# Order of projection jobs against the RG-LRU steps in the shared engine plan

A Trainium2 kernel in raw Bass, reviewed for correctness before it was run.

## The reference

~~~python
import math
import jax, jax.numpy as jnp
from jax import lax
import numpy as np
D_MODEL = 1024
BATCH = 1
SEQ = 1024
DEPTH = 1
CTX_LEN = 256
GRID_W = 64
D_MIX = D_MODEL
D_LRU = D_MIX // 2
LRU_BLOCKS = 8
LRU_BLOCK_W = D_LRU // LRU_BLOCKS
CONV_W = 4
LRU_C = 8.0
GLA_HEADS = 4
D_GLA_V = D_MIX - D_LRU
D_GLA_K = D_GLA_V // 2
GLA_DK = D_GLA_K // GLA_HEADS
GLA_DV = D_GLA_V // GLA_HEADS
GATE_RANK = 16
GATE_TAU = 16.0
GLA_CHUNK = 64
N_EXPERTS = 32
TOP_K = 4
D_EXPERT = D_MODEL
SWIGLU_LIMIT = 7.0
SWIGLU_ALPHA = 1.702
MOE_BLOCK = 128
N_MOD = 6
DEEPNORM_ALPHA = (2.0 * DEPTH) ** 0.25
DEEPNORM_BETA = (8.0 * DEPTH) ** -0.25
LN_EPS = 1e-5
RMS_EPS = 1e-6
SPLIT_SIZES = (D_LRU, D_LRU, D_GLA_K, D_GLA_K, D_GLA_V, D_GLA_V, GATE_RANK)
D_IN = sum(SPLIT_SIZES)
SPLIT_POINTS = tuple(sum(SPLIT_SIZES[:i + 1]) for i in range(len(SPLIT_SIZES) - 1))
kernel_name = "hymba_rglru_gla_moe_dit_layer"
f32 = jnp.float32
def layer_norm(x, g, b):
    xf = x.astype(f32)
    mu = xf.mean(-1, keepdims=True)
    var = jnp.square(xf - mu).mean(-1, keepdims=True)
    return ((xf - mu) * lax.rsqrt(var + LN_EPS) * g.astype(f32) + b.astype(f32)).astype(x.dtype)
def ada_mod(cvec, w, b):
    m = jax.nn.silu(cvec) @ w + b
    return jnp.split(m[..., None, :], N_MOD, axis=-1)
def modulate(x, shift, scale):
    return x * (1.0 + scale) + shift
def centred_dwconv(u, w, b):
    pad_l = CONV_W // 2
    pad_r = CONV_W - 1 - pad_l
    L = u.shape[-2]
    up = jnp.pad(u, [(0, 0)] * (u.ndim - 2) + [(pad_l, pad_r), (0, 0)])
    out = b
    for tap in range(CONV_W):
        out = out + up[..., tap:tap + L, :] * w[tap]
    return out
def to_col_major(t, rows):
    B_, L, C = t.shape
    return t.reshape(B_, rows, GRID_W, C).transpose(0, 2, 1, 3).reshape(B_, L, C)
def from_col_major(t, rows):
    B_, L, C = t.shape
    return t.reshape(B_, GRID_W, rows, C).transpose(0, 2, 1, 3).reshape(B_, L, C)
def _linear_combine(left, right):
    a_l, b_l = left
    a_r, b_r = right
    return a_l * a_r, a_r * b_l + b_r
def rglru_scan(u, h0, w_a, b_a, w_x, b_x, lam):
    B_, L, _ = u.shape
    ub = u.reshape(B_, L, LRU_BLOCKS, LRU_BLOCK_W)
    r = jax.nn.sigmoid(jnp.einsum('blnc,ncd->blnd', ub, w_a).reshape(B_, L, D_LRU) + b_a)
    i = jax.nn.sigmoid(jnp.einsum('blnc,ncd->blnd', ub, w_x).reshape(B_, L, D_LRU) + b_x)
    log_a = (-LRU_C * jax.nn.softplus(-lam.astype(f32))) * r.astype(f32)
    a = jnp.exp(log_a)
    b = jnp.sqrt(-jnp.expm1(2.0 * log_a)) * (i * u).astype(f32)
    b = b.at[:, 0].add(a[:, 0] * h0)
    _, h = lax.associative_scan(_linear_combine, (a, b), axis=1)
    return h
def gla_chunked(q, k, v, log_alpha, s0):
    B_, H, L, _ = q.shape
    n = L // GLA_CHUNK
    def chunks(t):
        return t.astype(f32).reshape(B_, H, n, GLA_CHUNK, t.shape[-1])
    qc, kc, vc, lac = chunks(q), chunks(k), chunks(v), chunks(log_alpha)
    bcum = jnp.cumsum(lac, axis=-2)
    btot = bcum[..., -1:, :]
    q_dec = qc * jnp.exp(bcum)
    k_dec = kc * jnp.exp(-bcum)
    k_end = kc * jnp.exp(btot - bcum)
    mask = jnp.tril(jnp.ones((GLA_CHUNK, GLA_CHUNK), dtype=bool))
    scores = jnp.where(mask, jnp.einsum('bhnik,bhnjk->bhnij', q_dec, k_dec), 0.0)
    o_intra = jnp.einsum('bhnij,bhnjv->bhniv', scores, vc)
    chunk_kv = jnp.einsum('bhnjk,bhnjv->bhnkv', k_end, vc)
    decay_tot = jnp.exp(btot[..., 0, :])
    def step(s, inp):
        dec, kv = inp
        return dec[..., None] * s + kv, s
    s_final, s_starts = lax.scan(step, s0, (jnp.moveaxis(decay_tot, 2, 0), jnp.moveaxis(chunk_kv, 2, 0)))
    s_starts = jnp.moveaxis(s_starts, 0, 2)
    o_inter = jnp.einsum('bhnik,bhnkv->bhniv', q_dec, s_starts)
    o = (o_intra + o_inter).reshape(B_, H, L, GLA_DV)
    return o, s_final
def mix_stream(u, rows, lru_init, gla_init, w_in, conv_w, conv_b, lru_wa, lru_ba, lru_wx, lru_bx,
               lru_lam, gla_wa, gla_ba):
    B_, L, _ = u.shape
    proj = u @ w_in
    x_lru, gate_lru, q, k, v, g, a_low = jnp.split(proj, SPLIT_POINTS, axis=-1)
    if rows is None:
        x_lru = centred_dwconv(x_lru, conv_w, conv_b)
    else:
        x_lru = centred_dwconv(x_lru.reshape(B_, rows, GRID_W, D_LRU), conv_w, conv_b).reshape(B_, L, D_LRU)
        q, k, v, a_low = (to_col_major(t, rows) for t in (q, k, v, a_low))
    def heads(t):
        return t.reshape(B_, L, GLA_HEADS, -1).transpose(0, 2, 1, 3)
    qh = heads(q) * (GLA_DK ** -0.5)
    kh = heads(k)
    vh = heads(v)
    lru_states, gla_states, h_dirs, o_dirs = [], [], [], []
    for d in range(2):
        xs = x_lru if d == 0 else jnp.flip(x_lru, 1)
        h = rglru_scan(xs, lru_init[d], lru_wa[d], lru_ba[d], lru_wx[d], lru_bx[d], lru_lam[d])
        lru_states.append(h[:, -1])
        h_dirs.append(h if d == 0 else jnp.flip(h, 1))
        la = heads(jax.nn.log_sigmoid((a_low @ gla_wa[d] + gla_ba[d]).astype(f32)) / GATE_TAU)
        seqs = (qh, kh, vh, la) if d == 0 else tuple(jnp.flip(t, 2) for t in (qh, kh, vh, la))
        o, s = gla_chunked(*seqs, gla_init[d])
        gla_states.append(s)
        o_dirs.append(o if d == 0 else jnp.flip(o, 2))
    h_lru = h_dirs[0] + h_dirs[1]
    o_gla = (o_dirs[0] + o_dirs[1]).transpose(0, 2, 1, 3).reshape(B_, L, D_GLA_V)
    if rows is not None:
        o_gla = from_col_major(o_gla, rows)
    return (h_lru, gate_lru, o_gla, g), jnp.stack(lru_states), jnp.stack(gla_states)
def merge_heads(h_lru, gate_lru, o_gla, g, gla_norm_g, w_out):
    y_lru = h_lru * jax.nn.gelu(gate_lru.astype(f32))
    B_, L, _ = o_gla.shape
    oh = o_gla.reshape(B_, L, GLA_HEADS, GLA_DV)
    oh = oh * lax.rsqrt(jnp.mean(jnp.square(oh), -1, keepdims=True) + RMS_EPS)
    y_gla = oh.reshape(B_, L, D_GLA_V) * gla_norm_g.astype(f32) * jax.nn.silu(g.astype(f32))
    y = jnp.concatenate([y_lru, y_gla], axis=-1).astype(w_out.dtype)
    return y @ w_out
def moe_ffn(h, w_router, b_router, w_gate, b_gate, w_up, b_up, w_down, b_down):
    B_, L, D = h.shape
    xt = h.reshape(-1, D)
    T = xt.shape[0]
    logits = (xt @ w_router + b_router).astype(f32)
    top_v, top_i = lax.top_k(logits, TOP_K)
    top_w = jax.nn.softmax(top_v, axis=-1)
    n_assign = T * TOP_K
    expert_flat = top_i.reshape(-1)
    token_flat = jnp.arange(n_assign, dtype=jnp.int32) // TOP_K
    w_flat = top_w.reshape(-1)
    order = jnp.argsort(expert_flat)
    e_sorted = expert_flat[order]
    counts = jnp.bincount(expert_flat, length=N_EXPERTS)
    starts = jnp.cumsum(counts) - counts
    padded = (counts + MOE_BLOCK - 1) // MOE_BLOCK * MOE_BLOCK
    pad_ends = jnp.cumsum(padded)
    pad_starts = pad_ends - padded
    rank = jnp.arange(n_assign, dtype=jnp.int32) - starts[e_sorted]
    dest = pad_starts[e_sorted] + rank
    n_blocks = -(-(n_assign + N_EXPERTS * (MOE_BLOCK - 1)) // MOE_BLOCK)
    n_rows = n_blocks * MOE_BLOCK
    row_token = jnp.zeros((n_rows,), jnp.int32).at[dest].set(token_flat[order])
    row_weight = jnp.zeros((n_rows,), f32).at[dest].set(w_flat[order])
    block_expert = jnp.minimum(
        jnp.searchsorted(pad_ends, jnp.arange(n_blocks, dtype=jnp.int32) * MOE_BLOCK, side='right'),
        N_EXPERTS - 1)
    def expert_block(args):
        tok, e = args
        xb = xt[tok]
        gate = jnp.minimum(xb @ w_gate[e] + b_gate[e], SWIGLU_LIMIT)
        up = jnp.clip(xb @ w_up[e] + b_up[e], -SWIGLU_LIMIT, SWIGLU_LIMIT)
        act = (up + 1.0) * gate * jax.nn.sigmoid(SWIGLU_ALPHA * gate)
        return act @ w_down[e] + b_down[e]
    y_rows = lax.map(expert_block, (row_token.reshape(n_blocks, MOE_BLOCK), block_expert))
    y_rows = y_rows.reshape(n_rows, D) * row_weight[:, None].astype(y_rows.dtype)
    y = jnp.zeros_like(xt).at[row_token].add(y_rows.astype(xt.dtype))
    return y.reshape(B_, L, D)
def setup_inputs(seed: int = 0) -> dict:
    key = jax.random.key(seed)
    ks = jax.random.split(key, 32)
    nrm = lambda k, shape, s: jax.random.normal(k, shape, f32) * s
    a_init = jax.random.uniform(ks[13], (DEPTH, 2, D_LRU), f32, 0.9, 0.999)
    root = a_init ** (1.0 / LRU_C)
    lru_lam = jnp.log(root) - jnp.log1p(-root)
    return {
        "x": nrm(ks[0], (BATCH, SEQ, D_MODEL), 1.0),
        "c": nrm(ks[1], (BATCH, D_MODEL), 1.0),
        "ctx": nrm(ks[2], (BATCH, CTX_LEN, D_MODEL), 1.0),
        "c_ctx": nrm(ks[3], (D_MODEL,), 1.0),
        "w_ada": nrm(ks[4], (DEPTH, D_MODEL, N_MOD * D_MODEL), 0.5 * D_MODEL ** -0.5),
        "b_ada": nrm(ks[5], (DEPTH, N_MOD * D_MODEL), 0.02),
        "w_in": nrm(ks[6], (DEPTH, D_MODEL, D_IN), D_MODEL ** -0.5),
        "conv_w": nrm(ks[7], (DEPTH, CONV_W, D_LRU), CONV_W ** -0.5),
        "conv_b": nrm(ks[8], (DEPTH, D_LRU), 0.02),
        "lru_wa": nrm(ks[9], (DEPTH, 2, LRU_BLOCKS, LRU_BLOCK_W, LRU_BLOCK_W), LRU_BLOCK_W ** -0.5),
        "lru_ba": nrm(ks[10], (DEPTH, 2, D_LRU), 0.02),
        "lru_wx": nrm(ks[11], (DEPTH, 2, LRU_BLOCKS, LRU_BLOCK_W, LRU_BLOCK_W), LRU_BLOCK_W ** -0.5),
        "lru_bx": nrm(ks[12], (DEPTH, 2, D_LRU), 0.02),
        "lru_lam": lru_lam,
        "gla_wa": nrm(ks[14], (DEPTH, 2, GATE_RANK, D_GLA_K), GATE_RANK ** -0.5),
        "gla_ba": nrm(ks[15], (DEPTH, 2, D_GLA_K), 0.1),
        "gla_norm_g": 1.0 + nrm(ks[16], (DEPTH, D_GLA_V), 0.02),
        "w_out": nrm(ks[17], (DEPTH, D_MIX, D_MODEL), DEEPNORM_BETA * D_MIX ** -0.5),
        "ln1_g": 1.0 + nrm(ks[18], (DEPTH, D_MODEL), 0.02),
        "ln1_b": nrm(ks[19], (DEPTH, D_MODEL), 0.02),
        "w_router": nrm(ks[20], (DEPTH, D_MODEL, N_EXPERTS), D_MODEL ** -0.5),
        "b_router": nrm(ks[21], (DEPTH, N_EXPERTS), 0.01),
        "w_gate": nrm(ks[22], (DEPTH, N_EXPERTS, D_MODEL, D_EXPERT), D_MODEL ** -0.5),
        "b_gate": nrm(ks[23], (DEPTH, N_EXPERTS, D_EXPERT), 0.02),
        "w_up": nrm(ks[24], (DEPTH, N_EXPERTS, D_MODEL, D_EXPERT), D_MODEL ** -0.5),
        "b_up": nrm(ks[25], (DEPTH, N_EXPERTS, D_EXPERT), 0.02),
        "w_down": nrm(ks[26], (DEPTH, N_EXPERTS, D_EXPERT, D_MODEL), DEEPNORM_BETA * D_EXPERT ** -0.5),
        "b_down": nrm(ks[27], (DEPTH, N_EXPERTS, D_MODEL), 0.02),
        "ln2_g": 1.0 + nrm(ks[28], (DEPTH, D_MODEL), 0.02),
        "ln2_b": nrm(ks[29], (DEPTH, D_MODEL), 0.02),
    }
def reference(x, c, ctx, c_ctx, w_ada, b_ada, w_in, conv_w, conv_b, lru_wa, lru_ba, lru_wx, lru_bx,
              lru_lam, gla_wa, gla_ba, gla_norm_g, w_out, ln1_g, ln1_b, w_router, b_router, w_gate,
              b_gate, w_up, b_up, w_down, b_down, ln2_g, ln2_b):
    B_ = x.shape[0]
    rows = x.shape[1] // GRID_W
    zero_lru = jnp.zeros((2, B_, D_LRU), f32)
    zero_gla = jnp.zeros((2, B_, GLA_HEADS, GLA_DK, GLA_DV), f32)
    for l in range(DEPTH):
        sh1, sc1, g1, sh2, sc2, g2 = ada_mod(c, w_ada[l], b_ada[l])
        sh1c, sc1c, g1c, sh2c, sc2c, g2c = ada_mod(c_ctx[None], w_ada[l], b_ada[l])
        mix_params = (w_in[l], conv_w[l], conv_b[l], lru_wa[l], lru_ba[l], lru_wx[l], lru_bx[l],
                      lru_lam[l], gla_wa[l], gla_ba[l])
        raw_ctx, lru_ctx_state, gla_ctx_state = mix_stream(
            modulate(ctx, sh1c, sc1c), None, zero_lru, zero_gla, *mix_params)
        raw_lat, _, _ = mix_stream(
            modulate(x, sh1, sc1), rows, lru_ctx_state, gla_ctx_state, *mix_params)
        y = merge_heads(*raw_lat, gla_norm_g[l], w_out[l])
        x = layer_norm(DEEPNORM_ALPHA * x + g1 * y, ln1_g[l], ln1_b[l])
        moe_params = (w_router[l], b_router[l], w_gate[l], b_gate[l], w_up[l], b_up[l], w_down[l], b_down[l])
        x = layer_norm(DEEPNORM_ALPHA * x + g2 * moe_ffn(modulate(x, sh2, sc2), *moe_params),
                       ln2_g[l], ln2_b[l])
        if l < DEPTH - 1:
            y_c = merge_heads(*raw_ctx, gla_norm_g[l], w_out[l])
            ctx = layer_norm(DEEPNORM_ALPHA * ctx + g1c * y_c, ln1_g[l], ln1_b[l])
            ctx = layer_norm(DEEPNORM_ALPHA * ctx + g2c * moe_ffn(modulate(ctx, sh2c, sc2c), *moe_params),
                             ln2_g[l], ln2_b[l])
    return x
_drawn_inputs = setup_inputs
def setup_inputs(seed=0):
    import zlib
    import numpy as np
    out = dict(_drawn_inputs(seed))
    spreads = {}
    factors = {'ctx': 4.037,
     'conv_b': 3.101,
     'lru_ba': 64.0,
     'lru_bx': 119.883,
     'gla_wa': 4.223,
     'gla_ba': 8.0,
     'gla_norm_g': 37.414,
     'b_router': 32.773,
     'b_gate': 31.714,
     'b_up': 43.958,
     'b_down': 8.0,
     'ln2_g': 7.34,
     'ln2_b': 21.507}
    for name, (base, spread) in spreads.items():
        noise = np.random.default_rng([zlib.crc32(name.encode()), seed]).standard_normal(out[name].shape)
        drawn = base * np.exp(spread * noise) if base else spread * noise
        out[name] = __import__('jax').numpy.asarray(drawn.astype(out[name].dtype))
    for name, factor in factors.items():
        out[name] = (out[name] * factor).astype(out[name].dtype)
    return out
~~~

## The kernel before

This version passed the check below.

Parts that the change does not touch are left out, as marked.

~~~python
import math
from contextlib import ExitStack
import concourse.bass as bass
from concourse import mybir
ALU = mybir.AluOpType
ACT = mybir.ActivationFunctionType
AX_X = mybir.AxisListType.X
F32 = mybir.dt.float32
I32 = mybir.dt.int32
U32 = mybir.dt.uint32
P = 128
BANK = 512
ds = bass.ds
class Chain:
    def __init__(self, eng, sem):
        self.eng, self.sem, self.n = eng, sem, 0
    def link(self, ins):
        self.n += 1
        ins.then_inc(self.sem, 1)
        self.eng.wait_ge(self.sem, self.n)
def layer(nc, x, c, ctx, c_ctx, w_ada, b_ada, w_in, conv_w, conv_b, lru_wa, lru_ba, lru_wx, lru_bx,
          lru_lam, gla_wa, gla_ba, gla_norm_g, w_out, ln1_g, ln1_b, w_router, b_router, w_gate,
          b_gate, w_up, b_up, w_down, b_down, ln2_g, ln2_b, out):
    SEQ, D = x.shape[1], x.shape[2]
    CTX = ctx.shape[1]
    L = SEQ + CTX
    GRID_W = 64
    ROWS = SEQ // GRID_W
    KD = D // P
    NT, NTC = SEQ // P, CTX // P
    D_LRU = conv_w.shape[2]
    JL = D_LRU // P
    DK, DV = 64, 128
    HEADS = (D - D_LRU) // DV
    PAIRS = HEADS // 2
    RANK = gla_wa.shape[2]
    CH = 64
    NCH, NCHC = SEQ // CH, CTX // CH
    NE, TOPK = w_router.shape[2], 4
    ALPHA = 2.0 ** 0.25
    LN_EPS, RMS_EPS = 1e-5, 1e-6
    LIMIT, SWIGLU = 7.0, 1.702
    HT, QR = 64, 32
    QW = D // 4
    MAXJ = NE - 1 + SEQ * TOPK // P
    OUTER, INNER = 16, 4
    assert OUTER * INNER >= MAXJ + 1
    JOBS = OUTER * INNER
    JW = JOBS + 4
    GUP, DNP = 8, 4
    NC = 8
    J_TYP, J_ORD, J_E, J_FIRST, J_LIVE, J_NJ, J_STORED, J_THREE = range(8)
    TROWS = OUTER * INNER + 4
    NOTOKEN = 1 << 20
    segs_all = [(0, 512), (512, 1024), (1024, L)]
    segs_lat = segs_all[:2]
    h2_dram = nc.dram_tensor("h2_rows", [SEQ, D], F32).ap()
    acc_dram = nc.dram_tensor("stream_rows", [SEQ, D], F32).ap()
    tab_dram = nc.dram_tensor("job_table", [P, NC], I32).ap()
    ctxs = ExitStack()
    with ctxs:
        def sb(name, shape, dt=F32):
            return ctxs.enter_context(nc.sbuf_tensor(name, shape, dt))
        def sem(name):
            return ctxs.enter_context(nc.semaphore(name))
# ... lines 66 to 77 left out
        C_C, C_CTX, C_BADA, C_CONVW, C_CONVB = 0, 8, 16, 32, 48
        C_BA, C_BX, C_LAM, C_GBA, C_GN, NPAR = 52, 60, 68, 76, 80, 84
        AW = 45056
# ... lines 81 to 94 left out
        O_YT, O_XL, O_QT, O_KT, O_V, O_AL, O_U, O_L, O_W, O_Z = (
            0, 8192, 13312, 15360, 17920, 23040, 24320, 34560, 39680, 42752)
        YT = reg(O_YT, KD, SEQ)
        XL = reg(O_XL, JL, L)
        QT = reg(O_QT, PAIRS, SEQ)
        KT = reg(O_KT, PAIRS, L)
        V = reg(O_V, NT + NTC, HEADS * DV)
        AL = reg(O_AL, L)
        wada1 = [reg(off, 2, 4 * BANK) for off in (0, 4096, O_U, O_U + 4096)]
        AS = 2 * P
        wada2, ada_sum = reg(O_Z, KD, AS), reg(O_Z + KD * AS, AS)
        ada_flat = adarow[:, :, :].rearrange("p a b -> p (a b)")
        arow1 = ada_flat[:, 2048:2048 + BANK]
        prow = reg(O_L, P)
        xin = reg(O_QT, NT + NTC, D)
        uT = reg(O_U, KD, L)
        wv = reg(4096, KD, BANK)
        WRING = 3
        wring = [reg(O_W + 1024 * s, KD, P) for s in range(WRING)]
        lA, lB, lC, lT = (reg(O_L + L * i, L) for i in range(4))
        lH = YT[:, 0:JL]
        gelu_ = reg(O_L + 4096, 2, BANK)
        gLA = reg(O_XL, 2, L)
        gMask = reg(O_XL + 3 * L, L)
        gZ = [gLA, reg(O_W, 2, L)]
        gBC = [reg(O_XL + 2 * L, L), reg(AW - L, L)]
        gQ = [reg(off, 2, SEQ) for off in (O_L, O_W)]
        gK = [reg(off + 2048, 2, SEQ) for off in (O_L, O_W)]
        NSLOT = 2 + NCH
        gKT = reg(O_U, 2, NT + NTC, P)
        gS = reg(O_U + 2560, 2, NSLOT, DV)
        gSc = reg(O_U + 7168, 2, 2, 2, P)
        gN = reg(O_U + 8192, NT, 2, P)
        wout = reg(O_XL, KD, D)
        O_X1 = 24576
        X1 = reg(O_X1, NT, D)
        o = O_X1 + 8192
        xres = reg(o, 2, D); o += 2048
        ybuf = reg(o, 2, D); o += 2048
        h2b = reg(o, 2, D); o += 2048
        h2T = reg(o, KD, P); o += 1024
        ln1r = reg(o, 2, D); o += 2048
        wrt = reg(o, KD, NE); o += 256
        o += 2048
        O_RT = o
        o = O_X1 + 18432
        OH = reg(o, NT, TOPK, NE); o += 1024
        Mx = reg(o, NT, NE); o += 256
        Mc = reg(o, NT, NE); o += 256
        lgt = reg(o, NT, NE); o += 256
        mx8 = reg(o, NT, 8); o += 64
        ix8 = reg(o, NT, 8).bitcast(U32); o += 64
        ixf = reg(o, NT, 8); o += 64
        ev = reg(o, NT, TOPK); o += 32
        iot = reg(o, NE); o += 32
        assert o <= AW
        o = 18432
        tmpO = reg(o, NT, TOPK, NE); o += 1024
        Gx = reg(o, NT, NE); o += 256
        rt = reg(o, 16, NE); o += 512
        pos, posi = reg(o, NT, TOPK), reg(o + 32, NT, TOPK).bitcast(I32); o += 64
        slotf, jobf = reg(o, NT, TOPK), reg(o + 32, NT, TOPK); o += 64
        loi, hii = reg(o, NT, TOPK).bitcast(I32), reg(o + 32, NT, TOPK).bitcast(I32); o += 64
        empty = reg(o, 4, JOBS); o += 4 * JOBS
        over = reg(o, NT, NE); o += 256
        first_is = reg(o, NT, P); o += NT * P
        spread4 = reg(o, P); o += P
        quarter_of = reg(o, 4); o += 4
        chunk0 = reg(o, 1); o += 1
        rank0 = reg(o, NT); o += NT
        first4 = reg(o, 4); o += 4
        first_id = reg(o, 4); o += 4
        assert o <= 24576
        slot_is = reg(O_X1, NT, TOPK, P)
        job_is = reg(O_X1 + 4096, NT, TOPK, JOBS, 2)
        lw = lruw[:, :, :].rearrange("p a b -> p (a b)")
        topw = lw[:, 512:544].rearrange("p (t k) -> p t k", t=NT)
        id1 = lw[:, 544:576].rearrange("p (t k) -> p t k", t=NT)
        sidx, sidxq = lw[:, 612:613].bitcast(U32), lw[:, 614:615].bitcast(U32)
        wcol, wcolq = lw[:, 616:617], lw[:, 618:619]
        brt = lw[:, 640:672]
        ioti2 = lw[:, 672:704].bitcast(I32)
        tokid = lw[:, 704:736].bitcast(I32).rearrange("p (t k) -> p t k", t=NT)
        tok1 = lw[:, 736:737].bitcast(I32)
        iota_i = lw[:, 768:896].bitcast(I32)
        o = 1024
        rows2 = lw[:, o:o + 8 * JOBS].rearrange("p (h j a) -> p h j a", h=4, a=2); o += 8 * JOBS
        row_w = lw[:, 0:4 * JW].rearrange("p (h j) -> p h j", h=4)
        tok_f = lw[:, o:o + 4 * JW].bitcast(I32).rearrange("p (h j) -> p h j", h=4); o += 4 * JW
        assert o <= 2048
        CW = D // 4
        tok_g = reg(O_X1 + 18432, 4, JW).bitcast(I32)
        gidx = lw[:, 1808:1812].bitcast(U32)
        slots = masks[:, 0, :].bitcast(F32)
        jobcol = masks[:, 1, 0:JOBS].bitcast(F32)
        tabc = small[:, 32:32 + NC].bitcast(I32)
        st, mv = small[:, 0:12], small[:, 12:14]
        ln_sum, ln_neg, ln_sq, ln_std, ln_r = (small[:, c:c + NT] for c in (16, 24, 40, 48, 56))
        fmask = reg(AW - P, P)
        eps_ln, eps_rms = sb("eps_ln", [P, 1]), sb("eps_rms", [P, 1])
        csil = sb("csil", [P, KD, 2])
        wa_sb = sb("wa_sb", [P, 2, 2 * P])
        decay = sb("decay", [P, 2, 2, NCH + NCHC])
        ssq, rr = par[:, C_BADA:C_BADA + 2 * NT], par[:, C_C:C_C + 2 * NT]
        ring = [reg(2048 * q, 2, D) for q in range(GUP + DNP)]
        o = O_X1 + 8192
        xg = reg(o, D); o += 1024
        xT = reg(o, KD, P); o += 1024
        gb = reg(o, D); o += 1024
        ub = reg(o, D); o += 1024
        sg = reg(o, D); o += 1024
        aT = reg(o, KD, P); o += 1024
        yb = reg(o, D); o += 1024
        ebias = reg(o, 3, D); o += 3072
        assert o <= AW
        xacc = reg(16384, 2, D)
        brow = adarow[0:1, 0:3, :].rearrange("p a b -> p (a b)")
        mod2 = ada1[:, :, :, :].rearrange("p a b c -> p (a b c)")[:, 0:2 * KD].rearrange("p (s k) -> p s k", s=2)
        fin = reg(0, NT, D)
        ln2r = reg(8192, 2, D)
        lnx = reg(10240, 2, D)
        EARLY = 4
        last_is = reg(O_X1 + 4096, EARLY, P)
        last_tok = lw[:, 620:621]
        psall = ctxs.enter_context(nc.psum_tensor("psall", [P, 8 * BANK], F32))
        ps = [psall[:, i * BANK:(i + 1) * BANK] for i in range(8)]
        psG, psU = psall[:, 0:2 * BANK], psall[:, 2 * BANK:4 * BANK]
        psT, psY = psall[:, 4 * BANK:6 * BANK], psall[:, 6 * BANK:8 * BANK]
        FULL = [(0, P, 0, 0, D)]
        HALF = [(HT * j, HT * j + HT, 0, BANK * j, BANK) for j in range(2)]
        QUARTER = [(QR * j, QR * j + QR, BANK, QW * j, QW) for j in range(4)]
        JOB_KINDS = {4: (FULL, 0, D), 3: (HALF + QUARTER, 0, BANK + QW), 2: (HALF, 0, BANK), 1: (QUARTER, BANK, BANK + QW)}
        QUARTER_AT = {1: 0, 3: HT}
        settled = sem("settled")
        var_ready, std_ready = sem("var_ready"), sem("std_ready")
        vch, ach, pch = sem("vector_chain"), sem("scalar_chain"), sem("pool_chain")
        const_ready = sem("const_ready")
        d_par, d_lruw, d_bada, d_wv = sem("d_par"), sem("d_lruw"), sem("d_bada"), sem("d_wv")
        d_wada = [sem(f"d_wada{i}") for i in range(4)]
        d_adaw, ada2_mm, arow1_out, arow1_ready, ada_summed = (
            sem("d_adaw"), sem("ada2_mm"), sem("arow1_out"), sem("arow1_ready"), sem("ada_summed"))
        d_x = [sem(f"d_x{i}") for i in range(3)]
        d_win = [sem(f"d_win{i}") for i in range(WRING)]
        par_turned, par_ready, cs_ready = sem("par_turned"), sem("par_ready"), sem("cs_ready")
        ada_used, ada1_ready, adarow_done = sem("ada_used"), sem("ada1_ready"), sem("adarow_done")
        x_turned, uT_act, uT_dve = sem("x_turned"), sem("uT_act"), sem("uT_dve")
        proj_done, proj_act, proj_dve, conv_started = sem("proj_done"), sem("proj_act"), sem("proj_dve"), sem("conv_started")
        lru_mm, lru_sig, lru_exp, lru_b2, lru_sqrt, lru_ix, lru_done, cl_ready = (
            sem("lru_mm"), sem("lru_sig"), sem("lru_exp"), sem("lru_b2"), sem("lru_sqrt"), sem("lru_ix"),
            sem("lru_done"), sem("cl_ready"))
        lru_cb, gated = sem("lru_cb"), sem("gated")
        z_mm, z_min, z_abs, z_log, cum_step, ends_in = (
            sem("z_mm"), sem("z_min"), sem("z_abs"), sem("z_log"), sem("cum_step"), sem("ends_in"))
        eq_act, ends_exp, qk_decayed = sem("eq_act"), sem("ends_exp"), sem("qk_decayed")
        ke_turned, ke_ready, kv_mm, s_ready, gla_const = (
            sem("ke_turned"), sem("ke_ready"), sem("kv_mm"), sem("s_ready"), sem("gla_const"))
        sc_mm, sc_ready, o_mm, ssq_ready, rms_root, rr_ready, on_act, on_dve, on_turned, gla_done = (
            sem("sc_mm"), sem("sc_ready"), sem("o_mm"), sem("ssq_ready"), sem("rms_root"), sem("rr_ready"),
            sem("on_act"), sem("on_dve"), sem("on_turned"), sem("gla_done"))
        d_wout, d_ln1 = sem("d_wout"), sem("d_ln1")
        d_xres = [sem("d_xres0"), sem("d_xres1")]
        out_mm, y_gated, x1_ready, h2_ready, h2_stored, h2_turned, h2T_ready, logit_mm = (
            sem("out_mm"), sem("y_gated"), sem("x1_ready"), sem("h2_ready"), [sem("h2_stored0"), sem("h2_stored1")],
            sem("h2_turned"), sem("h2T_ready"), sem("logit_mm"))
        d_rt, sel_ready, rank_mm = sem("d_rt"), sem("sel_ready"), sem("rank_mm")
        list_in, list_mm, list_ready, half_mm = sem("list_in"), sem("list_mm"), sem("list_ready"), sem("half_mm")
        x_scaled, x_stored = sem("x_scaled"), [sem("x_stored0"), sem("x_stored1")]
        iota_ready, top_exp_in, top_exp, tab_stored, tab_ready = (
            sem("iota_ready"), sem("top_exp_in"), sem("top_exp"), sem("tab_stored"), sem("tab_ready"))
        tab_col, moe_clear, mod_turned = sem("tab_col"), sem("moe_clear"), sem("mod_turned")
        y_biased, w_now = sem("y_biased"), sem("w_now")
        d_gu = [sem(f"d_gu{q}") for q in range(GUP)]
        d_dn = [sem(f"d_dn{q}") for q in range(DNP)]
        d_bias, d_bdn, bias_spread, bdn_spread = sem("d_bias"), sem("d_bdn"), sem("bias_spread"), sem("bdn_spread")
        gu_used, dn_used, gu_free = sem("gu_used"), sem("dn_used"), sem("gu_free")
        xg_ready, xT_ready = sem("xg_ready"), sem("xT_ready")
        g_biased, sg_ready, u_clipped, ug_ready, act_ready = (
            sem("g_biased"), sem("sg_ready"), sem("u_clipped"), sem("ug_ready"), sem("act_ready"))
        act_turned, aT_act, aT_dve = sem("act_turned"), sem("aT_act"), sem("aT_dve")
        y_dve, y_stored, yq_stored, yb_free = sem("y_dve"), sem("y_stored"), sem("yq_stored"), sem("yb_free")
        gidx_ready, sidx_ready = sem("gidx_ready"), sem("sidx_ready")
        d_fin = [sem(f"d_fin{t}") for t in range(NT)]
        d_ln2, ln2_scaled, fin_ready, fin_stored = (
            sem("d_ln2"), sem("ln2_scaled"), sem("fin_ready"), sem("fin_stored"))
        row_mid, row_sq = sem("row_mid"), sem("row_sq")
        JB = 5
        CQ, CK, CV = 2 * D_LRU, 2 * D_LRU + PAIRS * P, 2 * D_LRU + 2 * PAIRS * P
        CG = CV + HEADS * DV
        CA = CG + HEADS * DV
        jobs = []
        tiles = [("conv", j, j * P, P) for j in range(JL)]
        tiles += [("k", j, CK + j * P, P) for j in range(PAIRS)]
        tiles += [("alow", 0, CA, RANK)]
        tiles += [("q", j, CQ + j * P, P) for j in range(PAIRS)]
        tiles += [("gate", j, D_LRU + j * P, P) for j in range(JL)]
        tiles += [("g", j, CG + j * P, P) for j in range(HEADS)]
        for n, (kind, j, c0, w) in enumerate(tiles):
            if n == JL:
                jobs += [("v", T, None, None) for T in range(NT + NTC)]
            for s in (segs_all if kind in ("conv", "k", "alow") else segs_lat):
                jobs.append((kind, j, s, n))
        by_act = [k in ("gate", "g") or (k == "v" and j % 2 == 0) for k, j, _, _ in jobs]
        counts, freed = [0, 0], []
        for a in by_act:
            counts[0 if a else 1] += 1
            freed.append((0 if a else 1, counts[0 if a else 1]))
        NPA, NPV = counts
        job_of = {(k, j, s): i for i, (k, j, s, _) in enumerate(jobs)}
        plan, at_job, at_ada, NADA = [("job", i) for i in range(3)], 3, 0, 16
        for lstep in range(2 * JL):
            plan += [("gate_r", lstep), ("job", at_job), ("ada", at_ada), ("job", at_job + 1), ("gate_i", lstep),
                     ("decay", lstep), ("job", at_job + 2), ("ada", at_ada + 1), ("job", at_job + 3), ("scan", lstep)]
            at_job += 4
            at_ada += 2
        plan.append(("ada", NADA))
        prep = [("z", 0), ("z", 1), ("zln", 0), ("zln", 1), ("cum", 0), ("cum", 1), ("eqk", 0), ("gqk", 0), ("eqk", 1),
                ("gqk", 1)]
        for i in range(at_job, len(jobs)):
            plan.append(("job", i))
            if prep:
                plan.append(prep.pop(0))
        assert not prep and at_ada == NADA
        last_tile = {n: i for i, (_, _, _, n) in enumerate(jobs) if n is not None}
        def arena_rev(ap, n):
            return ap[:, n - 1::-1]
        def uT_in(n):
            v = ps[4 + n % 4]
            return v[:, :].rearrange("p (i w r) -> p w i r", i=4, r=4) if n < 16 else v[:, 0:CTX]
        def uT_out(n):
            if n >= 16:
                return uT[:, n % 8, SEQ:L]
            return uT[:, n % 8, BANK * (n // 8):BANK * (n // 8 + 1)].rearrange("p (w i r) -> p w i r", i=4, r=4)
        def grid_half(ap, seg):
            w0, w1 = seg[0] // ROWS, seg[1] // ROWS
            return ap.rearrange("p (r w) -> p w r", w=GRID_W)[:, w0:w1, :]
        def grid_cols(ap, w0, w1):
            return ap.rearrange("p (r w) -> p w r", w=GRID_W)[:, w0:w1, :]
        def half(ap):
            return ap[:, :].rearrange("p (w r) -> p w r", r=ROWS)
        order = [[NCH + i for i in range(NCHC)] + list(range(NCH)),
                 [NCH + NCHC - 1 - i for i in range(NCHC)] + list(range(NCH))[::-1]]
        def slot(n):
            return n % 2 if n < NCHC else 2 + n - NCHC
        NS = NCHC + NCH
        def settle(eng):
            eng.sem_inc(settled, 1)
        KEY_GROUPS = [(0, [(0, t) for t in range(4)]), (1, [(0, t) for t in range(4, 8)]),
                      (2, [(0, 8), (0, 9), (1, 8), (1, 9)]), (3, [(1, t) for t in range(4)]),
                      (0, [(1, t) for t in range(4, 8)])]
        STATE_GROUPS = [list(range(8)), list(range(8, 16)), list(range(16, NS - 1))]
        def state_at(pr, g, d, n):
            before_ = 2 * sum(len(m) for m in STATE_GROUPS[:g]) + d * len(STATE_GROUPS[g])
            return 2 * pr * (NS - 1) + before_ + STATE_GROUPS[g].index(n) + 1
        def chunked(ap):
            return ap.rearrange("p (a b i) -> p b a i", a=4, b=KD)
        def natural(ap):
            return ap.rearrange("p (b a i) -> p b a i", a=4, b=KD)
        def o_at(T, h):
            return ps[4 + 2 * h + T // 4][:, (T % 4) * P:(T % 4 + 1) * P]
        def total(T):
            return psall[:, 2 * T * BANK:(2 * T + 2) * BANK] if T < EARLY else fin[:, T]
        block = ctxs.enter_context(nc.Block())
        @block.sync
        def _(sp):
            wada_v = w_ada[0].rearrange("(k p) n -> p k n", p=P)
            for j in range(4):
                sp.dma_start(wada1[j], wada_v[:, 2 * j:2 * j + 2, 0:4 * BANK]).then_inc(d_wada[j], 16)
            x_v = x[0].rearrange("(i r s w) d -> s i w r d", i=4, r=4, s=2)
            def grid_columns(s):
                for i in range(4):
                    sp.dma_start(xin[:, 4 * s + i], x_v[s, i]).then_inc(d_x[s], 16)
            win_v = w_in[0].rearrange("(k p) n -> p k n", p=P)
            def proj_tile(n):
                _, _, c0, w = tiles[n]
                if n >= WRING:
                    sp.wait_ge(proj_done, last_tile[n - WRING] + 1)
                sp.dma_start(wring[n % WRING][:, :, 0:w], win_v[:, :, c0:c0 + w]).then_inc(d_win[n % WRING], 16)
            def ada_piece(i):
                if i:
                    sp.wait_ge(ada_summed, i)
                c0 = 2 * D + i * AS
                sp.dma_start(wada2, wada_v[:, :, c0:c0 + AS]).then_inc(d_adaw, 16)
            grid_columns(0)
            proj_tile(0)
            grid_columns(1)
            sp.dma_start(xin[:, 8:10], ctx[0].rearrange("(t p) d -> p t d", p=P)).then_inc(d_x[2], 16)
            for n in range(1, WRING):
                proj_tile(n)
            sp.wait_ge(const_ready, 2)
            for d in range(2):
                for g, w in ((0, lru_wa), (1, lru_wx)):
                    for h in range(2):
                        q = (d * 2 + g) * JL
                        sp.dma_start(lruw[64 * h:64 * h + 64, q:q + JL, 64 * h:64 * h + 64],
                                     w[0, d].rearrange("(j h) c e -> h c j e", h=2)[h]).then_inc(d_lruw, 16)
            ada_piece(0)
            sp.wait_ge(arow1_out, 1)
            sp.dma_start(ada_flat, b_ada[0:1, 2 * D:6 * D].partition_broadcast(P).rearrange("p a n -> p (a n)")).then_inc(d_bada, 16)
            for j in range(4):
                sp.dma_start(wa_sb[32 * j:32 * j + RANK, :, :], gla_wa[0].rearrange("d r n -> r d n")).then_inc(d_lruw, 16)
            sp.wait_ge(ada_used, 1)
            sp.dma_start(wv, win_v[:, :, CV:CV + BANK]).then_inc(d_wv, 16)
            at_tile = WRING
            for what, i in plan:
                if what == "ada" and i + 1 < NADA:
                    ada_piece(i + 1)
                if what == "job" and at_tile < len(tiles) and i == last_tile[at_tile - WRING]:
                    proj_tile(at_tile)
                    at_tile += 1
            assert at_tile == len(tiles)
            sp.wait_ge(ke_turned, 10)
            sp.dma_start(wout, w_out[0].rearrange("(k p) n -> p k n", p=P)).then_inc(d_wout, 16)
            sp.wait_ge(gla_done, 32)
            sp.wait_ge(gla_done, 4)
            sp.dma_start(xres[:, 0], x[0, 0:P, :]).then_inc(d_xres[0], 16)
            for i, v in enumerate((ln1_g, ln1_b)):
                sp.dma_start(ln1r[:, i], v.partition_broadcast(P).rearrange("p a n -> p (a n)")).then_inc(d_ln1, 16)
            sp.dma_start(wrt, w_router[0].rearrange("(k p) e -> p k e", p=P)).then_inc(d_rt, 16)
            sp.dma_start(brt, b_router.partition_broadcast(P).rearrange("p a n -> p (a n)")).then_inc(d_rt, 16)
            def gu_pieces(e, u):
                for q in range(GUP):
                    if u is not None:
                        sp.wait_ge(gu_used, GUP * u + (q + 1))
                    w_v = (w_gate, w_up)[q % 2][0].rearrange("e (q c p) n -> e q p c n", c=2, p=P)[:, q // 2]
                    sp.dma_start(ring[q], w_v[ds(e, 1)].rearrange("a p c n -> p (a c) n")).then_inc(d_gu[q], 16)
            for t in range(NT + 1):
                if t == NT:
                    sp.wait_ge(out_mm, 2 * NT)
                    gu_pieces(0, None)
                if t < NT:
                    if t >= 2:
                        sp.wait_ge(x1_ready, t - 1)
                    if t:
                        sp.dma_start(xres[:, t % 2], x[0, t * P:(t + 1) * P, :]).then_inc(d_xres[t % 2], 16)
                if t >= 1:
                    sp.wait_ge(h2_ready, t)
                    sp.dma_start(h2_dram[(t - 1) * P:t * P, :], h2b[:, (t - 1) % 2]).then_inc(h2_stored[(t - 1) % 2], 16)
                    sp.wait_ge(x_scaled, t)
                    sp.dma_start(acc_dram[(t - 1) * P:t * P, :], xacc[:, (t - 1) % 2]).then_inc(x_stored[(t - 1) % 2], 16)
            sp.wait_ge(x1_ready, NT)
            sp.wait_ge(tab_col, 1)
            sp.dma_start(tab_dram, tabc).then_inc(tab_stored, 16)
            sp.wait_ge(tab_stored, 16)
            sp.dma_start(tab[0:1, :], tab_dram[0:TROWS].rearrange("a b -> (a b)").unsqueeze(0)).then_inc(tab_ready, 16)
            sp.wait_ge(tab_ready, 16)
            def dn_pieces(e, u):
                for q in range(DNP):
                    sp.wait_ge(dn_used, DNP * u + (q + 1))
                    w_v = w_down[0].rearrange("e (q c p) n -> e q p c n", c=2, p=P)[:, q]
                    sp.dma_start(ring[GUP + q], w_v[ds(e, 1)].rearrange("a p c n -> p (a c) n")).then_inc(d_dn[q], 16)
            def bias_rows(e):
                for g, b_v in enumerate((b_gate, b_up)):
                    sp.dma_start(brow[:, g * D:(g + 1) * D], b_v[0][ds(e, 1)]).then_inc(d_bias, 16)
            def down_row(e):
                sp.dma_start(brow[:, 2 * D:3 * D], b_down[0][ds(e, 1)]).then_inc(d_bdn, 16)
            for b in range(2):
                sp.wait_ge(x_stored[b], 8 * NT)
            sp.wait_ge(moe_clear, 1)
            bias_rows(0)
            with sp.Fori(0, OUTER) as o4:
                live = sp.value_load(tab[0:1, ds(o4 * (INNER * NC) + J_LIVE, 1)], min_val=0, max_val=1)
                with sp.If(live > 0):
                    with sp.Fori(0, INNER) as i4:
                        u = o4 * INNER + i4
                        nxt = sp.value_load(tab[0:1, ds(u * NC + (2 * NC + J_FIRST), 1)], min_val=0, max_val=1)
                        with sp.If(nxt > 0):
                            e = sp.value_load(tab[0:1, ds(u * NC + (2 * NC + J_E), 1)], min_val=0, max_val=NE - 1)
                            spread = sp.value_load(tab[0:1, ds(u * NC + (NC + J_ORD), 1)], min_val=16, max_val=16 * NE)
                            sp.wait_ge(bias_spread, spread)
                            settle(sp)
                            bias_rows(e)
                            gu_pieces(e, u)
                        now = sp.value_load(tab[0:1, ds(u * NC + (NC + J_FIRST), 1)], min_val=0, max_val=1)
                        with sp.If(now > 0):
                            ed = sp.value_load(tab[0:1, ds(u * NC + (NC + J_E), 1)], min_val=0, max_val=NE - 1)
                            with sp.If(u > 0):
                                spread = sp.value_load(tab[0:1, ds(u * NC + J_ORD, 1)], min_val=16, max_val=16 * NE)
                                sp.wait_ge(bdn_spread, spread)
                                settle(sp)
                            down_row(ed)
                            dn_pieces(ed, u)
                        sp.nop()
                    sp.nop()
            njobs = sp.value_load(tab[0:1, J_NJ:J_NJ + 1], min_val=SEQ * TOPK // P, max_val=MAXJ)
            others = sp.value_load(tab[0:1, ds(njobs * NC + J_STORED, 1)], min_val=16, max_val=16 * P)
            sp.wait_ge(gu_used, njobs * GUP)
            settle(sp)
            for i, v in enumerate((ln2_g, ln2_b)):
                sp.dma_start(ln2r[:, i], v.partition_broadcast(P).rearrange("p a n -> p (a n)")).then_inc(d_ln2, 16)
            sp.wait_ge(y_stored, others)
            settle(sp)
            for t in range(EARLY):
                sp.dma_start(fin[:, t], acc_dram[t * P:(t + 1) * P, :]).then_inc(d_fin[t], 16)
            sp.wait_ge(y_stored, njobs * 16)
            settle(sp)
            for t in range(EARLY, NT):
                sp.dma_start(fin[:, t], acc_dram[t * P:(t + 1) * P, :]).then_inc(d_fin[t], 16)
            for t in range(NT):
                sp.wait_ge(fin_ready, t + 1)
                sp.dma_start(out[0, t * P:(t + 1) * P, :], fin[:, t]).then_inc(fin_stored, 16)
            sp.wait_ge(fin_stored, 16 * NT)
        def gate_up(pe, kind, u, order_, k0, k1):
            if k0 == 0:
                pe.wait_ge(xT_ready, u + 1)
                pe.wait_ge(gu_free, u + 1)
            sweeps = {4: ("full",), 3: ("half", "quarter"), 2: ("half",), 1: ("quarter",)}[kind]
            for sweep in sweeps:
                for k in range(k0, k1):
                    for g in range(2):
# ... lines 504 to 577 left out
        def _(pe):
# ... lines 579 to 623 left out
            def decay_logits(pr, d):
# ... lines 625 to 628 left out
                else:
                    pe.wait_ge(adarow_done, NADA)
                    pe.wait_ge(lru_sig, 12 * JL)
                    e, cnt = freed[job_of["alow", 0, segs_all[2]]]
                    pe.wait_ge((proj_act, proj_dve)[e], cnt)
                for b, (s0, s1) in enumerate(segs_all):
                    pe.matmul(ps[JB + b][:, 0:s1 - s0], wa_sb[:, d, pr * P:(pr + 1) * P], AL[:, s0:s1],
                              start=True, stop=True).then_inc(z_mm, 1)
            for what, i in plan:
                if what in ("gate_r", "gate_i"):
                    g, (j, d) = what == "gate_i", (i // 2, i % 2)
# ... lines 640 to 658 left out
                if what == "z":
                    decay_logits(0, i)
                if what != "job" or i < 3:
                    continue
                kind, j, seg, n = jobs[i]
# ... lines 664 to 817 left out
            pe.wait_ge(gla_done, 4)
            pe.wait_ge(adarow_done, NADA + 1)
            for q in range(2 * KD):
                mm = pe.transpose(ps[6][:, 2 * NE + 2 * q:2 * NE + 2 * q + 2],
# ... lines 822 to 906 left out
        def _(act):
# ... lines 908 to 957 left out
            act.wait_ge(cl_ready, 2)
            for what, i in plan:
                if what == "z":
                    if i == 0:
# ... lines 962 to 1137 left out
        def _(dve):
# ... lines 1139 to 1212 left out
            nconv = 0
            for what, i in plan:
                if what == "ada":
                    if i:
                        dve.wait_ge(ada2_mm, i)
                        cols = slice((i - 1) * AS, i * AS)
                        dve.tensor_tensor(ada_flat[:, cols], ps[7][:, CTX:CTX + AS], ada_flat[:, cols], ALU.add).then_inc(adarow_done, 1)
                    if i < NADA:
                        if i == 0:
                            dve.wait_ge(const_ready, 3)
# ... lines 1223 to 1230 left out
                    else:
                        dve.wait_ge(adarow_done, NADA)
                        dve.tensor_scalar(adarow[:, 2], adarow[:, 2], 1.0, None, ALU.add).then_inc(adarow_done, 1)
                if what == "z":
# ... lines 1235 to 1249 left out
                elif what == "scan":
# ... lines 1251 to 1263 left out
                    else:
# ... lines 1265 to 1267 left out
                        dve.wait_ge(lru_done, i + 1)
                if what != "job":
                    continue
                kind, j, seg, n = jobs[i]
# ... lines 1272 to 1342 left out
            def gate_outputs(pr):
                for T in range(NT):
                    dve.wait_ge(on_turned, NT * pr + 4 * (T // 4) + 4)
                    for h in range(2):
                        H = 2 * pr + h
# ... lines 1348 to 1377 left out
            dve.wait_ge(gla_done, 32)
            dve.wait_ge(adarow_done, NADA + 1)
            nstat = [0]
            def stats(v):
# ... lines 1382 to 1527 left out
            U = small[:, 16:32]
# ... lines 1529 to 1678 left out
        def _(pool):
# ... lines 1680 to 1702 left out
            for i in range(2 * JL):
                pool.wait_ge(lru_sig, 6 * i + 6)
                pool.tensor_tensor(lC, lC, XL[:, i // 2], ALU.mult).then_inc(lru_ix, 1)
            pool.wait_ge(adarow_done, NADA + 1)
            for t in range(NT):
                pool.wait_ge(x1_ready, t + 1)
# ... lines 1709 to 1820 left out
_INS = ['x', 'c', 'ctx', 'c_ctx', 'w_ada', 'b_ada', 'w_in', 'conv_w', 'conv_b', 'lru_wa', 'lru_ba', 'lru_wx', 'lru_bx',
        'lru_lam', 'gla_wa', 'gla_ba', 'gla_norm_g', 'w_out', 'ln1_g', 'ln1_b', 'w_router', 'b_router', 'w_gate',
        'b_gate', 'w_up', 'b_up', 'w_down', 'b_down', 'ln2_g', 'ln2_b']
def kernel(**inputs):
# ... lines 1825 to 1830 left out
    for name in _INS:
        a = _np.ascontiguousarray(inputs[name])
        arrays[f"in_{name}_dram"] = a
        args.append(nc.dram_tensor(f"in_{name}_dram", a.shape, _mybir.dt.from_np(a.dtype), kind="ExternalInput").ap())
    args.append(nc.dram_tensor("out_dram", inputs["x"].shape, _mybir.dt.float32, kind="ExternalOutput").ap())
# ... lines 1836 to 1839 left out
~~~

## The change

The static `plan` fixes the order in which every engine that walks it works through projection jobs, RG-LRU steps and adaLN pieces. The change starts it with five projection jobs instead of three, so that all `JB = 5` job banks hold work before the first LRU gate matmul. The interleaving inside each LRU step stays the same. Every later job moves two places earlier, which leaves a shorter tail of jobs after the last scan.

~~~diff
--- before.py
+++ after.py
@@ -299,9 +299,9 @@
             counts[0 if a else 1] += 1
             freed.append((0 if a else 1, counts[0 if a else 1]))
         NPA, NPV = counts
         job_of = {(k, j, s): i for i, (k, j, s, _) in enumerate(jobs)}
-        plan, at_job, at_ada, NADA = [("job", i) for i in range(3)], 3, 0, 16
+        plan, at_job, at_ada, NADA = [("job", i) for i in range(5)], 5, 0, 16
         for lstep in range(2 * JL):
             plan += [("gate_r", lstep), ("job", at_job), ("ada", at_ada), ("job", at_job + 1), ("gate_i", lstep),
                      ("decay", lstep), ("job", at_job + 2), ("ada", at_ada + 1), ("job", at_job + 3), ("scan", lstep)]
             at_job += 4
~~~

## The check

The check is the build for the chip, then a run in the instruction-level simulator with its race detector on. The run must end, and the outputs must be finite and agree with the reference within bounds. The ways it can end:

A. it passes
B. a data race: two accesses to the same memory (SBUF, PSUM or DRAM) that nothing orders, a PSUM bank conflict among them
C. a semaphore race: a wait that different increments can meet, or an increment or clear that is not ordered with a wait and can change what the wait sees
D. deadlock or hang: instructions wait on each other for ever, whether the build finds the cycle, the simulator stops, or the run times out
E. NaN or inf turns up in an output or on the way
F. wrong values: finite, but they differ from the reference by more than the check allows
G. a read of memory that was never written or still holds another tile's data, or an access out of bounds
H. the build refuses the kernel: no space, an operand or instruction that the hardware rules do not allow, or a check of the builder such as low-precision accumulation
I. the chip stops the program with an error

## The review, before the run

**Job numbering.** With JL=4, PAIRS=2, HEADS=4 and NT+NTC=10, the jobs are:
- conv 0–11
- v 12–21
- k 22–27
- alow 28–30
- q 31–34
- gate 35–42
- g 43–50

**Plan before.** Jobs 0–2 come first, then eight steps of four jobs take 3–34. `at_job` ends at 35, exactly the first gate job, so every gate job follows `("scan", 7)`.

**Plan after.** Jobs 0–4 come first, and the steps take 5–36. Step 7 becomes gate_r 7, job 33, ada 14, job 34, gate_i 7, decay 7, **job 35**, ada 15, **job 36**, scan 7. Two gate jobs now precede the last scan on every engine that walks `plan`.

**Least trusted place: `gelu_` over `lT`.**
- `lT` is the fourth piece of `reg(O_L + L * i, L)`, at 38400..39680. `gelu_ = reg(O_L + 4096, 2, BANK)` is at 38656..39680, so it lies wholly inside `lT`.
- Step 7 has d=1. The natural use of `lT` there is the backward scan's temporary before it is added into `lH`.
- Gate jobs are `by_act`, so ACT writes the gelu. The product with `lH` needs two tensors. Pool's visible LRU loop only forms `lC * XL` and moves on to `adarow_done`, so the product falls to DVE, with `gated` freeing the gelu slots.
- The old version passed the race detector, so something ordered ACT's job-35 write after DVE's scan 7. Plan order alone does not order two engines.
- Bank reuse does not supply that order. With five job banks, job 35 reuses the bank of job 30 (alow), which DVE empties before scan 7.
- The weight slot does not supply it either. Tile 9 waits only for tile 6's `proj_done`.
- Waits at `("z", 0)` come after job 35 in the old plan. The remaining candidate is an ACT wait at the gate job for the last scan, `lru_done` at 8.

**Consequence.** ACT reaches job 35 and waits for `lru_done` 8, which DVE raises in scan 7. DVE reaches job 35 first in its own order and waits for ACT's gelu before multiplying. Scan 7 stands behind that wait, so neither engine moves. PE and SP then stall behind full banks and unmet counts.

If the old wait sits elsewhere, such as on ACT's side of the scan entry, the failure is instead a race on 38656..39680. The change passes only if `lT` is already dead by job 35. The relevant bodies are left out of the listing, so this remains an inference.

**Checked and found safe**
- PE's `i < 3: continue` still matches the three jobs issued before the loop. Jobs 3 and 4 run inside it, ahead of gate_r 0.
- Job 4 takes bank 4, which `uT_in` used for n=0,4,…,20. Job 2 reads the context columns of `uT`, so its waits should already cover the last evacuation of that bank.
- Gate and z logits use `ps[JB + b]`, banks 5–7. The ada sums use `ps[7][:, CTX:CTX+AS]`. Neither touches the job banks.
- Tile 1's weights, for jobs 3–5, are loaded up front because WRING=3.
- SP's `proj_tile` and `ada_piece` follow plan order. Job 5 before ada 0 triggers tile 4 after `proj_done` 6, which needs nothing later.
- `XL[:, 1]`, written by jobs 3 and 4, is separate from the `XL[:, 0]` that step 0 reads.
- `lH[:, 0]`, which gate jobs 35 and 36 need, is final after step 1.
- The tail has 14 jobs for 10 prep entries, so `assert not prep` holds. `at_ada` still ends at 16 and `assert at_tile == len(tiles)` holds.
- g jobs still come long after the v jobs, so `wv` under the upper half of `YT` is dead by then.
- Arithmetic, shapes and dtypes are unchanged.

Chances: A 14%, B 13%, C 2%, D 65%, E 1%, F 3%, G 1%, H 1%, I 0%.

Forecast: D

## The result

The version deadlocked.

~~~text
DeadlockException: Deadlock detected!
simulate(): machine quiescent with 17 timeline(s) still parked — deadlock:
  core 0 I-1208: parked on SemWait { wait: SyncWait { sync_type: semaphore, id: 119, ant_name: Some("ada_summed"), wait_mode: sem_ge_imm, wait_value: Some(16), wait_reg: None }, receive_overhead_ns: 12 }
  core 0 I-137: parked on SemWait { wait: SyncWait { sync_type: semaphore, id: 135, ant_name: Some("proj_done"), wait_mode: sem_ge_imm, wait_value: Some(39), wait_reg: None }, receive_overhead_ns: 0 }
  core 0 I-3587: parked on SemWait { wait: SyncWait { sync_type: semaphore, id: 145, ant_name: Some("lru_done"), wait_mode: sem_ge_imm, wait_value: Some(8), wait_reg: None }, receive_overhead_ns: 8 }
  core 0 I-3589: parked on DeviceAcquire { device: Engine { engine: Activation, component: WAIT_STAGE }, role: OTHER, parts: DeviceParts { mask: 65535, mode: 0 } }
  core 0 I-4651: parked on SemWait { wait: SyncWait { sync_type: semaphore, id: 136, ant_name: Some("proj_act"), wait_mode: sem_ge_imm, wait_value: Some(6), wait_reg: None }, receive_overhead_ns: 7 }
  core 0 I-4653: parked on DeviceAcquire { device: Engine { engine: DVE, component: WAIT_STAGE }, role: OTHER, parts: DeviceParts { mask: 65535, mode: 0 } }
  core 0 I-4655: parked on DeviceAcquire { device: Engine { engine: DVE, component: WAIT_STAGE }, role: OTHER, parts: DeviceParts { mask: 65535, mode: 0 } }
  core 0 I-4657: parked on DeviceAcquire { device: Engine { engine: DVE, component: WAIT_STAGE }, role: OTHER, parts: DeviceParts { mask: 65535, mode: 0 } }
  core 0 I-4659: parked on DeviceAcquire { device: Engine { engine: DVE, component: WAIT_STAGE }, role: OTHER, parts: DeviceParts { mask: 65535, mode: 0 } }
  core 0 I-4661: parked on DeviceAcquire { device: Engine { engine: DVE, component: WAIT_STAGE }, role: OTHER, parts: DeviceParts { mask: 65535, mode: 0 } }
  core 0 I-4663: parked on DeviceAcquire { device: Engine { engine: DVE, component: WAIT_STAGE }, role: OTHER, parts: DeviceParts { mask: 65535, mode: 0 } }
  core 0 I-4665: parked on DeviceAcquire { device: Engine { engine: DVE, component: WAIT_STAGE }, role: OTHER, parts: DeviceParts { mask: 65535, mode: 0 } }
  core 0 I-4667: parked on DeviceAcquire { device: Engine { engine: DVE, component: WAIT_STAGE }, role: OTHER, parts: DeviceParts { mask: 65535, mode: 0 } }
  core 0 I-6133: parked on SemWait { wait: SyncWait { sync_type: semaphore, id: 131, ant_name: Some("adarow_done"), wait_mode: sem_ge_imm, wait_value: Some(17), wait_reg: None }, receive_over
~~~

## The repair

A later version passed the same check. Against the failing version:

~~~diff
--- before.py
+++ after.py
@@ -280,36 +280,36 @@
         JB = 5
         CQ, CK, CV = 2 * D_LRU, 2 * D_LRU + PAIRS * P, 2 * D_LRU + 2 * PAIRS * P
         CG = CV + HEADS * DV
         CA = CG + HEADS * DV
         jobs = []
         tiles = [("conv", j, j * P, P) for j in range(JL)]
         tiles += [("k", j, CK + j * P, P) for j in range(PAIRS)]
         tiles += [("alow", 0, CA, RANK)]
         tiles += [("q", j, CQ + j * P, P) for j in range(PAIRS)]
+        tiles += [("g", j, CG + j * P, P) for j in range(HEADS)]
         tiles += [("gate", j, D_LRU + j * P, P) for j in range(JL)]
-        tiles += [("g", j, CG + j * P, P) for j in range(HEADS)]
         for n, (kind, j, c0, w) in enumerate(tiles):
             if n == JL:
                 jobs += [("v", T, None, None) for T in range(NT + NTC)]
             for s in (segs_all if kind in ("conv", "k", "alow") else segs_lat):
                 jobs.append((kind, j, s, n))
         by_act = [k in ("gate", "g") or (k == "v" and j % 2 == 0) for k, j, _, _ in jobs]
         counts, freed = [0, 0], []
         for a in by_act:
             counts[0 if a else 1] += 1
             freed.append((0 if a else 1, counts[0 if a else 1]))
         NPA, NPV = counts
         job_of = {(k, j, s): i for i, (k, j, s, _) in enumerate(jobs)}
         plan, at_job, at_ada, NADA = [("job", i) for i in range(5)], 5, 0, 16
         for lstep in range(2 * JL):
             plan += [("gate_r", lstep), ("job", at_job), ("ada", at_ada), ("job", at_job + 1), ("gate_i", lstep),
-                     ("decay", lstep), ("job", at_job + 2), ("ada", at_ada + 1), ("job", at_job + 3), ("scan", lstep)]
+                     ("decay", lstep), ("job", at_job + 2), ("job", at_job + 3), ("ada", at_ada + 1), ("scan", lstep)]
             at_job += 4
             at_ada += 2
         plan.append(("ada", NADA))
         prep = [("z", 0), ("z", 1), ("zln", 0), ("zln", 1), ("cum", 0), ("cum", 1), ("eqk", 0), ("gqk", 0), ("eqk", 1),
                 ("gqk", 1)]
         for i in range(at_job, len(jobs)):
             plan.append(("job", i))
             if prep:
                 plan.append(prep.pop(0))
~~~

## Which parts matter

Each of these was run through the same check:

- only the part of the repair at lines 289 to 290 (from `tiles += [("gate", j, D_LRU + j * P, P) for j in range(JL)]`) of the failing version: passed the check
- only the part of the repair at lines 306 to 306 (from `("decay", lstep), ("job", at_job + 2), ("ada", at_ada + 1), ("job", at`) of the failing version: deadlocked, as before

## Why

**The lines.** The fault comes from `plan, at_job, at_ada, NADA = [("job", i) for i in range(5)], 5, 0, 16` together with a tile list in which the gate tiles follow q directly.

- Jobs 0–11 are conv, 12–21 v, 22–27 k, 28–30 alow, 31–34 q, 35–42 gate and 43–50 g.
- With three leading jobs, the eight LRU steps consume jobs 3–34, and every gate job stands after `("scan", 7)`.
- With five leading jobs, the steps consume 5–36. Step 7 then ends decay 7, job 35, ada 15, job 36, scan 7, so two gate jobs precede the last scan.

**DVE.** In code order, job 35 stands before scan 7.
- I-4651 waits for `proj_act` 6. It is on DVE, judging by the instructions parked behind it on the DVE wait stage.
- `by_act` gives ACT the even v tiles, which are five jobs, and then the gate jobs. The sixth ACT release is therefore job 35.
- Behind that wait lie ada 15 and scan 7. Scan i brings `lru_done` to i + 1, as `dve.wait_ge(lru_done, i + 1)` in its branch indicates, so the value 8 needs scan 7.

**ACT.** I-3587 waits for `lru_done` 8, with I-3589 queued behind it on the Activation wait stage. `proj_act` 6, the release of job 35, has not been posted, so this wait stands before it in ACT's stream.

**The cycle.** ACT will not release job 35 until scan 7 has run, and DVE will not reach scan 7 until job 35 is released.

**The other parked lines.** These follow from the cycle.
- `ada_summed` 16 is the sum for piece 15. DVE, judging by the visible part of its ada branch, would make it at ada 15, behind job 35. SP's waits on that semaphore stop at 15, so the waiter is most likely PE.
- `proj_done` 39 is SP at `proj_tile(13)`, whose slot needs job 38.
- `adarow_done` 17 fits Pool's wait after its LRU loop. DVE posts that count at ada 16, which also stands behind job 35.

**The repair.** Moving the g tiles ahead of the gate tiles makes jobs 35–42 g and 43–50 gate. The steps still end at job 36, so both early jobs are now g jobs and all gate jobs come after scan 7. This part alone passed. It cures the fault, because the job and scan bodies remain as they were and the plan now puts scan 7 ahead of every gate job.

The other line, which puts `("job", at_job + 3)` ahead of `("ada", at_ada + 1)`, deadlocked alone as before. Jobs 35 and 36 still precede scan 7 under it, so it has no part in the cure.

**Not settled.** The body of the gate job is left out, so the purpose of ACT's `lru_done` wait is inferred. `gelu_` occupies 38656..39680, inside `lT` at 38400..39680, which makes the wait look like protection of scan scratch. Whether a lower count would be safe is not shown. A lead of four jobs would still put job 35 before scan 7 and should deadlock too (not run).

## On a chip

It would hang on a chip as well. The two waits form a cycle in the program itself, and the Trainium skill's page "Debugging Trainium Hangs" names an unsatisfiable set of semaphore waits as a cause of kernel hangs; no chip run is shown.

## The review in hindsight

The forecast was right. Counting the jobs decided it: "Two gate jobs now precede the last scan on every engine that walks `plan`." From the overlap of `gelu_` with `lT`, and from the failure of bank reuse and weight slots to order the two, the review inferred an ACT wait on `lru_done` 8. It then placed that wait against DVE's own order, and the tool shows exactly that wait.

Two details were weaker. The review described DVE's side as a wait "for ACT's gelu" and named no semaphore or value. `by_act` would have given it: five even v jobs, so job 35 is `proj_act` 6. It also said PE and SP stall "behind full banks and unmet counts". The output shows counts only: `ada_summed` 16, most likely PE's, and `proj_done` 39. Since ada 15 follows job 35 in the plan, the first of these could have been suspected, though the lines that wait for it on PE are left out.

## What to carry to other kernels

When a shared static schedule is shifted, recount which job lands in each step, especially where one kind of job ends and the next begins. For a job that waits for the last step of a phase, check that no engine taking part in both has to wait for that job before it reaches its own share of the step. For each job that crosses such a boundary, write down the semaphore value each engine waits for and the plan entry that raises it. A reordering that keeps every count the same can still close a cycle.
